# A change to a kernel

A Trainium2 kernel in Tile. Each change is traced through the code before it is run; then its result is given, and at the end why.

## The inputs

From the reference program:

~~~python
D_MODEL = 1024
BATCH = 1
SEQ = 1024
DEPTH = 2
DEC_BATCH = 8
DEC_SEQ = 4
PAST_LEN = 8192
PAGE_SIZE = 128
D_MIX = D_MODEL
D_POOL = D_MIX // 4
D_CONV = D_MIX // 4
D_MLA = D_MIX - D_POOL - D_CONV
POOL_WINDOWS = (2, 4, 8, 16)
POOL_GROUPS = len(POOL_WINDOWS)
POOL_GW = D_POOL // POOL_GROUPS
POOL_MAX = max(POOL_WINDOWS)
CONV_W = 3
N_HEADS = 4
V_DIM = D_MLA // N_HEADS
NOPE = 64
ROPE = 32
Q_LORA = 256
KV_LORA = 128
ROPE_THETA = 10000.0
QBLK = 128
EPS = 1e-6
NEG = -1e30
SM_SCALE = 1.0 / math.sqrt(NOPE + ROPE)
COL_WIDTHS = (D_POOL, D_POOL, D_CONV, D_CONV, D_CONV, D_CONV, Q_LORA, KV_LORA, ROPE, D_MLA)
D_IN = sum(COL_WIDTHS)
kernel_name = "hybrid_pool_conv_mla_decoder_step"
~~~

The reference program's inputs, by name, type and shape:

~~~text
x_prompt: float32 [1, 1024, 1024]
x_sample: float32 [8, 4, 1024]
cache_latent: float32 [2, 640, 128, 128]
cache_krope: float32 [2, 640, 128, 32]
state_pool: float32 [2, 8, 15, 256]
state_conv: float32 [2, 8, 2, 256]
page_table: int32 [8, 64]
c_prompt: float32 [1, 1024]
c_sample: float32 [8, 1024]
norm_g: float32 [2, 1024]
w_ada: float32 [2, 1024, 3072]
b_ada: float32 [2, 3072]
w_in: float32 [2, 1024, 2464]
pool_w: float32 [2, 4, 64, 64]
pool_scale: float32 [2, 256]
conv_w: float32 [2, 3, 256]
q_norm_g: float32 [2, 256]
w_uq: float32 [2, 256, 384]
qn_g: float32 [2, 64]
qr_g: float32 [2, 32]
kv_norm_g: float32 [2, 128]
kr_g: float32 [2, 32]
w_uk: float32 [2, 128, 256]
kn_g: float32 [2, 64]
w_uv: float32 [2, 128, 512]
w_out: float32 [2, 1024, 1024]
~~~

## The kernel

This version passes the check below. Parts that the changes do not touch are left out, as marked.

~~~python
import math
from contextlib import ExitStack
import numpy as np
import concourse.bass as bass
import concourse.tile as tile
from concourse import mybir
F32 = mybir.dt.float32
F32R = mybir.dt.float32r
BF16 = mybir.dt.bfloat16
I32 = mybir.dt.int32
AF = mybir.ActivationFunctionType
ALU = mybir.AluOpType
AX = mybir.AxisListType
PSUM = bass.MemoryType.PSUM
DRAM = bass.MemoryType.DRAM
D = 1024
SEQ = 1024
DEPTH = 2
NB = 8
NT = 4
NS = NB * NT
TOK = NS + SEQ
PAST = 8192
PAGE = 128
NPAGES = PAST // PAGE
NPOOL = 640
NH = 4
NOPE = 64
ROPE = 32
HD = NOPE + ROPE
EPS = 1e-6
# ... lines 32 to 34 left out
QW = 416
# ... lines 36 to 39 left out
KPC = 272
ADA = [o + 2 * c + i for c in range(4) for o in (8, 0) for i in range(2)] + list(range(16, 24))
def _build(nc, tc, a, ctx):
    v, s, g, te = nc.vector, nc.scalar, nc.gpsimd, nc.tensor
    s.preload_act_table_set("natural_log_exp_and_others")
    cp = ctx.enter_context(tc.tile_pool(name="cp", bufs=1))
# ... lines 46 to 48 left out
    dp = ctx.enter_context(tc.tile_pool(name="dp", bufs=1, space=DRAM))
    def slot(name):
        return big.tile([128, 4, TOK], F32, tag="B", name=name)
    def slot_r(name):
        return big.tile([128, 4, TOK], F32R, tag="B", name=name)
    def banks(stage):
        psum.close()
        pools.append((psum.enter_context(tc.tile_pool(name=f"pp{len(pools)}", bufs=1, space=PSUM, reuse_waits="tile")),
# ... lines 57 to 59 left out
        return pp.tile([128, 2, 512], F32, tag="kp", name=name, bufs=n)
# ... lines 61 to 66 left out
    def f(ap):
        return ap.bitcast(F32)
# ... lines 69 to 71 left out
        def tile(self, shape, *_, **__):
            n = int(np.prod(shape[1:]))
            x = self.t[0:shape[0], self.o:self.o + n]
            self.o += n
            if len(shape) == 3:
                x = x.rearrange("p (a b) -> p a b", a=shape[1])
            elif len(shape) == 4:
                x = x.rearrange("p (a b c) -> p a b c", a=shape[1], b=shape[2])
            return x
    def act(out, in_, func, **k):
        s.activation(out, in_, func, **k)
    def tt(out, x, y, op, e=None):
        (e or v).tensor_tensor(out, x, y, op)
    def mul(out, x, y, e=None):
        tt(out, x, y, ALU.mult, e)
    def add(out, x, y, e=None):
        tt(out, x, y, ALU.add, e)
    def sub(out, x, y, e=None):
        tt(out, x, y, ALU.subtract, e)
    def split(h, lo, src, e=None):
        s.copy(h, src)
        sub(lo, src, f(h), e)
# ... lines 94 to 104 left out
    cT = cp.tile([128, 8, 32], F32, name="cTt")
# ... lines 106 to 108 left out
    rep16, bmask, pq4 = part["rep16"][0:16], part["bmask"], part["pq4"]
# ... lines 110 to 112 left out
    epsT = cp.tile([128, 1], F32, name="epsT")
    v.memset(epsT, EPS)
    ones = cp.tile([128, 128], F32, name="ones")
    v.memset(ones, 1.0)
    negs = cp.tile([128, 128], F32, name="negs")
    v.memset(negs, -1.0)
    ident = cp.tile([128, 128], F32, name="ident")
    v.tensor_copy(ident, part["ident"])
    bmask16 = cp.tile([128, 2, 128], BF16, name="bmask16")
    v.tensor_copy(bmask16[:, 0], ident)
# ... lines 123 to 130 stand in the diff
    v.memset(poolw, 0.0)
    mod = [cp.tile([128, 24, 9], F32, name=f"mod{l}") for l in range(DEPTH)]
    us = cp.tile([128, 2, NB, 19], F32, name="us")
    vs = cp.tile([128, 2, NB, 6], F32, name="vs")
    def turn_f(out, in_):
        te.transpose(out, in_, ident)
    def rstd(out, ms, inv_n, tmp, e=None):
        e = e or v
        t0, t1 = tmp
        act(t0, ms, AF.Ln, scale=inv_n, bias=epsT)
        act(t0, t0, AF.Exp, scale=-0.5)
        mul(out, t0, t0, e)
        v.tensor_scalar(t1, ms, -0.5 * inv_n, -0.5 * EPS, ALU.mult, ALU.add)
        mul(out, out, t1, e)
        v.scalar_tensor_tensor(out, out, 1.5, t0, ALU.add, ALU.mult)
# ... lines 146 to 152 left out
    def proj(wts, xc, name):
        ps = [(ps2(name + "a"), ps1(name + "b")) for _ in wts]
        for k in range(8):
            hi, lo = xc(k)
# ... lines 157 to 166 left out
    def proj_chunk(o, wt, xc, c, ks=range(8)):
        for k in ks:
            hi, lo = xc(k)
# ... lines 170 to 172 left out
    def mm3(out, lh, ll, rh, rl, start=True, stop=True):
        te.matmul(out, lh, rh, start=start, stop=False)
        te.matmul(out, lh, rl, start=False, stop=False)
        te.matmul(out, ll, rh, start=False, stop=stop)
    with tc.tile_pool(name="sc", bufs=1, reuse_waits="tile") as pool:
# ... lines 178 to 182 left out
    def ada_load(l, n, step=8):
        w = slot(f"wada{l}_{n}").rearrange("p a b -> p (a b)")[:, 0:4096].rearrange("p (k n) -> p k n", k=8)
        for k in range(0, 8, step):
            nc.sync.dma_start(w[:, k:k + step], a["w_ada"][l, n][:, k:k + step])
        return w
# ... lines 188 to 203 left out
    def ada_copy(ps, pool, e=None):
        mg = pool.tile([128, TOK], F32, tag="un", name="adamg", bufs=4)[:, 0:512]
# ... lines 206 to 210 left out
    class P:
        pass
    def load_gains(l):
        r = P()
        t = cp.tile([128, 192], F32, tag="rows", name="rows")
        nc.sync.dma_start(t, a["rows"][l].to_broadcast([128, 192]))
        v.tensor_scalar_mul(t[:, 0:32], t[:, 0:32], SM)
        r.qr, r.kr, r.kv = t[:, 0:32], t[:, 32:64], t[:, 64:192]
        r.g = cp.tile([128, 1], F32, tag="gcol", name="gcol")
        v.memset(r.g, 1.0)
        gk = part["gqk"][0:NOPE, 2 * l:2 * l + 2]
        v.scalar_tensor_tensor(r.g[0:NOPE], gk[:, 0:1], SM, gk[:, 1:2], ALU.mult, ALU.mult)
        r.g3 = cp.tile([128, 3], F32, tag="gcol3", name="gcol3")
        g3 = part["gqk3"][:, 6 * l:6 * l + 6]
        v.scalar_tensor_tensor(r.g3, g3[:, 0:3], SM, g3[:, 3:6], ALU.mult, ALU.mult)
        add(r.g3, r.g3, part["isrope"])
        return r
    def load_small_w(l, r, wp, pool):
        w = pool.tile([128, 8, 128], F32, tag="wraw", name="wsmall", bufs=2).rearrange("p a b -> p (a b)")
        wq = w[:, 0:768].rearrange("p (c n) -> p c n", c=2)
        nc.sync.dma_start(wq, a["w_uq"][l])
        nc.sync.dma_start(w[:, 768:1024], a["w_uk"][l])
        for c in range(2):
# ... lines 234 to 242 stand in the diff
        split(r.wuv[:, 0], r.wuv[:, 1], w)
    def mla_norm(l, r, raw, pool):
        n = 9
        ms = pool.tile([128, n, 3], F32, tag="nms", name="nms")
        rs = pool.tile([128, n, 3], F32, tag="nrs", name="nrs")
        ta = pool.tile([128, n, 3], F32, tag="nta", name="nta")
        tb = pool.tile([128, n, 3], F32, tag="ntb", name="ntb")
        for m in range(0, n, 2):
            w = min(2, n - m)
            sq = pool.tile([128, TOK], F32, tag="un", name="nsq", bufs=4)[:, 0:w * QW].rearrange("p (n c) -> p n c", n=w)
            act(sq, raw[:, m:m + w, :], AF.Square)
            for i, (c0, c1) in enumerate(((0, 256), (256, 384), (384, 416))):
                v.tensor_reduce(ms[:, m:m + w, i:i + 1], sq[:, :, c0:c1], AX.X, ALU.add)
        for i, w in enumerate((256, 128, 32)):
            v.tensor_scalar_mul(ms[:, :, i], ms[:, :, i], 1.0 / w)
        rstd(rs, ms, 1.0, (ta, tb))
        ckv, kr = raw[:, :, 256:384], raw[:, :, 384:416]
# ... lines 260 to 272 left out
    def mla_turn(raw, m, cT_):
# ... lines 274 to 276 left out
        split(cT_[:, 0], cT_[:, 1], pc[:, 0:384], v)
    def mla_tile(l, r, raw, rc, m, pool, qk, cT_, nxt, vout=None):
        q, k = qk
        mul(k[:, :, NOPE:HD], raw[:, m, 384:416].unsqueeze(1).to_broadcast([128, NH, ROPE]),
            ones[:, 0:32].unsqueeze(1).to_broadcast([128, NH, ROPE]), g)
        pq = psm("qps")
        for c in range(2):
            sl = slice(c * 128, (c + 1) * 128)
            mm3(pq[:, 0:384], cT_[:, 0, sl], cT_[:, 1, sl], r.wuq[:, 0, c], r.wuq[:, 1, c], c == 0, c == 1)
# ... lines 286 to 288 left out
        sq = pool.tile([128, NH, HD], F32, tag="qsq", name="qsq")
        act(sq, pqv, AF.Square, scale=rq)
        ms = pool.tile([128, 3, NH], F32, tag="qms", name="qms")
        v.tensor_reduce(ms[:, 0, :].unsqueeze(2), sq[:, :, 0:NOPE], AX.X, ALU.add)
        v.tensor_reduce(ms[:, 2, :].unsqueeze(2), sq[:, :, NOPE:HD], AX.X, ALU.add)
# ... lines 294 to 300 stand in the diff
        act(sk, pkv, AF.Square)
        if vout is not None:
            yield
            yield
            pv = psm("vps")
            mm3(pv, cT_[:, 0, sl], cT_[:, 1, sl], r.wuv[:, 0], r.wuv[:, 1])
            s.copy(vout, pv)
        rs = pool.tile([128, 3, NH], F32, tag="qrs", name="qrs")
        ta = pool.tile([128, 3, NH], F32, tag="qta", name="qta")
        tb = pool.tile([128, 3, NH], F32, tag="qtb", name="qtb")
        v.tensor_reduce(ms[:, 1, :].unsqueeze(2), sk, AX.X, ALU.add)
        v.tensor_scalar_mul(ms[:, 2, :], ms[:, 2, :], NOPE / ROPE)
        rstd(rs, ms, 1.0 / NOPE, (ta, tb))
        bc = lambda i, w: rs[:, i, :].unsqueeze(2).to_broadcast([128, NH, w])
        mul(q[:, :, 0:NOPE], q[:, :, 0:NOPE], bc(0, NOPE))
        mul(k[:, :, 0:NOPE], k[:, :, 0:NOPE], bc(1, NOPE))
        x = q[:, :, NOPE:HD]
        mul(x, x, bc(2, ROPE))
# ... lines 319 to 329 left out
        for _ in range(4):
# ... lines 331 to 333 left out
    def prompt_prep(l, r, raw, rc, pool):
        qk = qk_tiles(r, pool)
        cT_ = r.wp.tile([128, 2, 384])
# ... lines 337 to 355 left out
    S = P()
    S.R = cp.tile([128, 132], F32, name="Rnew")
    S.mn = cp.tile([128, 1], F32, name="mnew")
    def sample_prep(l, r, raw, rc, pool):
        qk = qk_tiles(r, pool)
        cT_ = r.wp.tile([128, 2, 384])
# ... lines 362 to 386 left out
        S.qa = cp.tile([128, NB, NH, NT], F32, tag="qa", name="qa")
# ... lines 388 to 393 left out
        for j in range(4):
            q = slice(32 * j, 32 * j + 32)
            for h in range(NH):
                v.tensor_copy(BD[q, :, 16 * j + 4 * h:16 * j + 4 * h + 4],
                              pt[q, h * 128:h * 128 + NS].rearrange("p (b t) -> p b t", b=NB))
        pn = psm("newsc")
        for h in range(NH):
            te.matmul(pn[32 * h:32 * h + 32, 0:NS], qkT[:, 0, h, :], qkT[:, 1, h, :], start=True, stop=True)
# ... lines 402 to 404 left out
        v.tensor_reduce(S.mn, sn, AX.X, ALU.max)
        nb = pool.tile([128, 1], F32, tag="snb", name="snb")
        v.tensor_scalar_mul(nb, S.mn, -1.0)
        act(sn, sn, AF.Exp, bias=nb, accum_out=S.R[:, 128:129])
# ... lines 409 to 411 left out
        v.tensor_copy(pT, pt[0:NS, 0:128])
        pr = psm("Rn")
        te.matmul(pr[:, 0:128], pT, raw[0:NS, 0, 256:384], start=True, stop=True)
        v.tensor_copy(S.R[:, 0:128], pr[:, 0:128])
# ... lines 416 to 505 stand in the diff
                h.rs.rearrange("p n (h o) -> p (n h) o", o=1).to_broadcast([128, 128, NT]), g)
        def addrope(h):
            add(h.sc, h.sc, h.pr)
        def colmax(h):
            h.mx = keep.tile([128, 16], F32, tag="mx", name="mx", bufs=2)
            v.tensor_reduce(h.mx.unsqueeze(2), h.sc.rearrange("p (n r) -> p r n", r=16), AX.X, ALU.max)
        def maxT(h, u):
            h.pm = (psr if u == NU - 1 else psm)("pm")
            turn_f(h.pm[0:16, 0:128], h.mx)
            v.tensor_reduce(M[:, u:u + 1], h.pm[0:16, 0:128], AX.X, ALU.max)
        def bcast(h, u):
            te.transpose(h.pm[:, 128:144], M[:, u:u + 1].to_broadcast([16, 128]), ident[0:16, 0:16])
        def expo(h, u):
            scv = h.sc.rearrange("p (n r) -> p n r", r=16)
            sub(scv, scv, h.pm[:, 128:144].unsqueeze(1).to_broadcast([128, 32, 16]))
        def expo_act(h, u):
            act(pbuf[u % 2][:, 0:512], h.sc, AF.Exp)
        def rowsum(h, u):
            v.tensor_reduce(RS[:, u % 2, :, u // 2, :].unsqueeze(3),
                            pbuf[u % 2][:, 0:512].rearrange("p (n h t) -> p h t n", h=NH, t=NT), AX.X, ALU.add)
        def pv(h, u, q):
            p = pbuf[u % 2]
            if q == 0:
# ... lines 529 to 536 stand in the diff
        ada = [(0, 4), (0, 5)] + [(1, n) for n in range(5)] if l == 0 else []
        A = P()
        def ada_step(u, q):
            c, odd = divmod(u, 2)
# ... lines 541 to 639 stand in the diff
            colmax(h)
            yield
            maxT(h, u)
            yield
            bcast(h, u)
# ... lines 645 to 650 left out
            yield
            for i in range(8):
                pv(h, u, i)
            pvend(h, u)
# ... lines 655 to 661 stand in the diff
        yield from tail
        yield
        ps = psm("R")
        rs = pool.tile([128, 276], F32, tag="Rsum", name="Rsum")
        pr, pm = [rs[:, 0:130], rs[:, 130:260]], rs[:, 260:276]
        for hf in range(2):
            o = ps[:, 130 * hf:130 * hf + 130]
            for b in range(NB):
                te.matmul(o[:, 0:128], selb[:, 28 - 4 * b:156 - 4 * b], O[:, 2 * b + hf, :],
                          start=(b == 0), stop=(b == NB - 1))
            te.matmul(o[:, 128:130], RS[:, hf].rearrange("p h b t -> p (h b t)"), ones[:, 0:2],
                      start=True, stop=True)
        te.matmul(ps[:, 260:276], rep16, M, start=True, stop=True)
        v.tensor_copy(rs, ps[:, 0:276])
        yield
        mm = pool.tile([128, 16], F32, tag="mm", name="mm")
        mul(mm, pm, bmask)
# ... lines 679 to 686 left out
        v.tensor_scalar_mul(acc, S.R[:, 0:129], wt[:, 2:3])
        for hf in range(2):
            v.scalar_tensor_tensor(acc, pr[hf][:, 0:129], wt[:, hf:hf + 1], acc, ALU.mult, ALU.add)
# ... lines 690 to 698 left out
        v.tensor_copy(aT, pt[:, 0:128])
        yield
        yield
        py = psr("yms")
# ... lines 703 to 714 stand in the diff
            SRC[h, 0] = t[0:HD, 0:2 * SEQ].rearrange("p (i t) -> p i t", i=2)
            for c in range(HD * h // 128, (HD * h + HD - 1) // 128 + 1):
                d0, d1 = max(128 * c, HD * h), min(128 * c + 128, HD * h + HD)
                nc.sync.dma_start(SRC[h, 0][d0 - HD * h:d1 - HD * h], qscr[l][d0 - 128 * c:d1 - 128 * c, :, c, :])
        def load_v(h, t):
            SRC[h, 1] = t[:, 2 * SEQ:3 * SEQ].rearrange("p (k c) -> p k c", k=8)
            nc.sync.dma_start(SRC[h, 1], vscr[l][:, :, h * 128:(h + 1) * 128])
        def qk_part(h, part, e):
            if part == 0:
                QK[h] = slot_r(f"qkT{h}")
            i, c = part // 2, slice(512 * (part % 2), 512 * (part % 2) + 512)
            hi, lo, src = QK[h][0:HD, 2 * i, c], QK[h][0:HD, 2 * i + 1, c], SRC[h, 0][:, i, c]
            if e is s:
                s.copy(hi, src)
            else:
                mul(hi, src, ones[0:HD, 0:1].to_broadcast([HD, 512]), e)
            sub(lo, src, f(hi), g)
        def v_part(h, part):
            if not vrs:
                vrs.append(flat(slot_r("VR"), 4096).rearrange("p (b i k c) -> p b i k c", b=2, i=2, k=8))
            VR[h] = vr = vrs[0][:, h % 2]
            k = slice(4 * part, 4 * part + 4)
# ... lines 737 to 753 stand in the diff
            if x >= len(tiles):
                return
            h, i = tiles[x]
            qk = QK[h]
            t = st[x] = P()
# ... lines 759 to 761 left out
            qs = slice(i * 128, (i + 1) * 128)
            cuts = [(0, n)] if n <= 512 else [(0, nh), (nh, n)]
            for c, (c0, c1) in enumerate(cuts):
                last = c1 == n
                w = slice(c0, max(c1, 256))
                mm3(sp[:, c, 0:w.stop - c0], qk[0:HD, 0, qs], qk[0:HD, 1, qs], qk[0:HD, 2, w], qk[0:HD, 3, w], True, not last)
                if last:
                    te.matmul(sp[:, c, c1 - c0 - 128:c1 - c0], bmask16[:, 0], bmask16[:, 1], start=False, stop=True)
            t.sp = sp[:, 0:len(cuts), 0:nh]
        def maxi(x):
# ... lines 772 to 774 left out
            t.mx = cp.tile([128, 2], F32, tag="pmx", name="pmx", bufs=6)
# ... lines 776 to 783 left out
                t.p = pool.tile([128, SEQ], F32, tag="P", name="P", bufs=4)
# ... lines 785 to 788 left out
        def denom(x):
            mx = dgs[x] = st[x].mx
# ... lines 791 to 814 left out
        gates = []
# ... lines 816 to 821 left out
        def pv(x, half):
# ... lines 823 to 826 left out
            po = st[x].po
# ... lines 828 to 835 left out
        def gate():
            while gates:
                h, c, po = gates.pop()
                mul(mixM[:, h, c], po[:, 0:256], mixM[:, h, c])
                mul(mixM[:, h, c], po[:, 256:512], mixM[:, h, c])
        mx = {}
        def mix_split(k, c=slice(0, TOK), e=g):
            if k // 2 not in mx:
                mx[k // 2] = slot_r(f"mx{l}_{k // 2}")
            m = mx[k // 2]
            split(m[:, 2 * (k % 2), c], m[:, 2 * (k % 2) + 1, c], mixA[:, k, c] if k < 4 else mixM[:, k - 4, c], e)
        w0 = []
        halves = (slice(0, TOK // 2), slice(TOK // 2, TOK))
        MIX = {13: (0, 0), 14: (0, 1), 15: (1, 0), 16: (1, 1), 17: (4, 0), 18: (4, 1), 19: (5, 0), 20: (5, 1),
               24: (2, 0), 25: (2, 1), 26: (3, 0), 27: (3, 1)}
        kst = ExitStack()
        keep = kst.enter_context(tc.tile_pool(name=f"sk{l}", bufs=1, side="right", reuse_waits="tile"))
        with tc.tile_pool(name=f"sa{l}", bufs=1, reuse_waits="tile") as pool:
            banks("cache")
# ... lines 855 to 861 stand in the diff
            expo(0, P0)
            scores(1)
            maxi(1)
            expo(1, P0)
            next(fin)
# ... lines 867 to 874 stand in the diff
                y, hh = x % 8, x // 8
# ... lines 876 to 881 stand in the diff
                expo(x + 2, P0)
                turn_split(x, 1)
                denom(x)
                gate()
                maxi(x + 3)
                if x % 2 and x > 3:
                    next(fin, None)
                if x > 1:
                    pv(x - 1 - x % 2, x % 2)
# ... lines 891 to 903 stand in the diff
                if x in MIX:
                    mix_split(MIX[x][0], halves[MIX[x][1]])
                if x == 25:
                    nc.sync.dma_start(src[:, 0:SEQ], a["w_out"][l, 0].rearrange("p k c -> p (k c)"))
                if x == 27:
                    mixA = None
# ... lines 910 to 913 left out
            for i in range(2):
                pv(len(tiles) - 1, i)
            gate()
            mix_split(7, e=v)
# ... lines 918 to 923 stand in the diff
    CHUNKS = [slice(n * CH, (n + 1) * CH) for n in range(3)]
    def sumsq(acc, x, k, pool):
        q = pool.tile([128, TOK], F32, tag="un", name="sqk", bufs=4) if k else acc
        act(q, x, AF.Square)
        if k:
            add(acc, acc, q, g if k < 6 else v)
    def sumsq_first(acc, xT, pool):
        ps = ms_tiles((ps1("ms0"), ps1("ms1"), ps2("ms2")[:, 0]))
        new = lambda: pool.tile([128, TOK], F32, tag="un", name="sqk", bufs=4)
        for k in range(6):
            q = acc if k == 1 else new()
            act(q, xT(k), AF.Square)
# ... lines 936 to 938 left out
            elif k % 2 == 0:
# ... lines 940 to 954 left out
    def norm_x(ps, acc, pool, then):
        rsx = pool.tile([128, TOK], F32, tag="un", name="rsx", bufs=4)
        ta = pool.tile([128, TOK], F32, tag="un", name="rta", bufs=4)
        def step(i, j):
            c = CHUNKS[i]
            t0, t2 = ta[:, c], acc[:, c]
# ... lines 961 to 971 left out
    def h_fused(l, xT, hT, k, rsx, c, e=None):
# ... lines 973 to 975 left out
        hi, lo = hT[k // 2][:, 2 * (k % 2), c], hT[k // 2][:, 2 * (k % 2) + 1, c]
        m = 4 * (k // 2) + k % 2
        A, Sh = mod[l][:, m, :], mod[l][:, m + 2, :]
# ... lines 979 to 992 left out
    def h_chunk(l, xT, hT, k, c):
# ... lines 994 to 997 left out
        A, Sh = mod[l][:, m, :], mod[l][:, m + 2, :]
# ... lines 999 to 1005 left out
    def h_low(xT, hT, k, cuts):
        hi, lo = hT[k // 2][:, 2 * (k % 2)], hT[k // 2][:, 2 * (k % 2) + 1]
# ... lines 1008 to 1040 left out
        for p, dst in ps:
# ... lines 1042 to 1051 left out
    def branch_a(l, i, hc, wts, mixA, pool):
        cv = vecs[l]
        u = pool.tile([128, TOK], F32, tag="un", name="u", bufs=4)
        for p, dst in proj1(wts(f"u{i}"), hc, "u"):
# ... lines 1056 to 1065 left out
        bufs = [(sa, ss[:, 0]), (sb, ss[:, 1])]
        cur = (u, U)
        w = 1
        lo, hi = slice(0, 64), slice(64, 128)
# ... lines 1070 to 1091 left out
        for p, dst in pieces(pa, pb):
# ... lines 1093 to 1096 left out
        for p, dst in proj1(wts(f"hc{i}"), hc, "hc"):
            s.copy(dst(vv), p)
        for p, dst in proj1(wts(f"cg{i}"), hc, "cg"):
# ... lines 1100 to 1118 left out
        for p, dst in proj1(wts(f"bg{i}"), hc, "bg"):
# ... lines 1120 to 1123 left out
    def weight_pools(l):
        st = ExitStack()
        return (st, st.enter_context(tc.tile_pool(name=f"wp{l}", bufs=1, reuse_waits="tile")),
                st.enter_context(tc.tile_pool(name=f"un{l}", bufs=1, reuse_waits="tile")))
# ... lines 1128 to 1130 left out
    for l in range(DEPTH):
# ... lines 1132 to 1138 left out
        with tc.manual_schedule():
            if l == 0:
# ... lines 1141 to 1144 left out
                wada = {0: ada_load(0, 0, 4)}
# ... lines 1146 to 1150 left out
            else:
# ... lines 1152 to 1157 left out
                ms = lambda i, x, start=True, stop=True: te.matmul(ps[i], negs, x[:, CHUNKS[i]], start=start, stop=stop)
# ... lines 1159 to 1173 left out
                gates = last = mx = w0 = wt = xo = None
# ... lines 1175 to 1179 left out
                mg = {3: ada_copy(gp, up, v)}
# ... lines 1181 to 1188 left out
            if l == 0:
                mg = {}
                keep_warm(4)
                mg[0] = ada_begin(0, 0, wada.pop(0), up, psr("adaps"))
                ada_end(0, 0, mg.pop(0), psm("adapt"))
                keep_warm(10)
                zmw = [split_w(w, wpool) for w in zmr]
                zmr = None
                wqr = {i: load_wq(l, wpool, i) for i in range(2)}
# ... lines 1198 to 1203 stand in the diff
                for j, i in parts:
                    pa, pb = zmp[j]
                    for n in chunks:
                        o, c = (pa[:, 0, 0:CH], pa[:, 1, 0:CH], pb[:, 0:CH])[n], CHUNKS[n]
                        te.matmul(o, zmw[j][:, i // 2, k, :], (lo if i == 1 else hi)[:, c],
                                  start=(k == 0 and i == 0), stop=(k == 7 and i == 1))
            fused = (0, 1, 2, 3, 5) if l else (1,)
            def scale(ks):
                for k in ks:
                    if k not in fused:
                        c = CHUNKS[2] if l and k in EARLY else slice(0, TOK)
                        mul(xT(k)[:, c], xT(k)[:, c], rsx[:, c], g)
# ... lines 1216 to 1229 left out
            for n in range(4):
# ... lines 1231 to 1249 left out
                if n == 0:
# ... lines 1251 to 1257 left out
                    else:
                        hi = ((0, 0), (1, 0), (0, 2), (1, 2))
# ... lines 1260 to 1279 left out
            mixM = slot("mixM")
# ... lines 1281 to 1283 left out
            for m in range(9):
                c0 = 0 if m == 0 else NS + 128 * (m - 1)
                ps = (psr, psm)[m]("rawps") if m < 2 else ps2("rawps")[:, 0, :]
                for k in range(8):
                    hi, lo = hc(k)
# ... lines 1289 to 1294 left out
            if l == 0:
                for i in range(DEPTH):
                    v.tensor_scalar(idx[i], ptr_i, 4.0, pq4[:, i:i + 1], ALU.mult, ALU.add)
# ... lines 1298 to 1300 left out
        for i in range(2):
            for j in range(2):
                q = slice(64 * j, 64 * j + 64)
# ... lines 1304 to 1309 left out
        def preps():
            yield from sample_prep(l, r, raw, rc, up)
            yield from prompt_prep(l, r, raw, rc, up)
        background.append(preps())
# ... lines 1314 to 1329 stand in the diff
        xos = []
        wst, wpool, up = weight_pools(l + 1)
        mc = lambda k: (mx[k // 2][:, 2 * (k % 2)], mx[k // 2][:, 2 * (k % 2) + 1])
        for j in range(8):
            for i in range(j, min(j + 2, 8)) if j == 6 else [j] * (j < 7):
                xo = up.tile([128, TOK], F32, tag="un", name="xo", bufs=4)
                nc.sync.dma_start(xo, a["xT"][:, i, :] if l == 0 else xscr[:, i, :])
                xos.append(xo)
            xo = xos.pop(0)
            wt = w0[:, 1] if j == 7 else load_w(a["w_out"][l, j], wpool) if j else w0[:, 0]
            if j == 1:
                split(w0[:, 1, 0], w0[:, 1, 1], load_raw(a["w_out"][l, 7], wpool), g)
            if l + 1 < DEPTH:
                if j % 4 == 0:
                    xn.append(slot(f"xn{l}_{j}"))
# ... lines 1345 to 1370 left out
            def end(i, final=l + 1 == DEPTH):
# ... lines 1372 to 1378 left out
                if i == 0:
                    last.sq = up.tile([128, TOK], F32, tag="un", name="sqk", bufs=4)
# ... lines 1381 to 1394 left out
def _consts():
# ... lines 1396 to 1406 left out
    c["dmask"] = np.where(np.arange(128)[None, :] <= np.arange(128)[:, None], 0.0, NEG).astype(f32)
    r = np.arange(128) % NS
    k = np.arange(NS)
    ok = (r[:, None] // NT == k[None, :] // NT) & (k[None, :] % NT <= r[:, None] % NT)
    c["nmask"] = np.where(ok, 0.0, NEG).astype(f32)
    sel = np.zeros((128, 156), f32)
    rep = np.zeros((16, 128), f32)
# ... lines 1414 to 1418 left out
    c["selb"], c["rep16"] = sel, np.concatenate([rep, np.zeros((112, 128), f32)])
    c["bmask"] = (r[:, None] // NT == np.arange(2 * NB)[None, :] // 2).astype(f32)
    rc = np.zeros((128, 2, 16), f32)
    for i in range(2):
        for j in range(2):
# ... lines 1424 to 1430 stand in the diff
    x = np.concatenate([i["x_sample"].reshape(NS, D), i["x_prompt"].reshape(SEQ, D)], axis=0)
    col = lambda w: w.reshape(8, 128, w.shape[1]).transpose(1, 0, 2)
    d["xT"] = col(x.T)
    d["cT"] = col(np.concatenate([i["c_prompt"], i["c_sample"]], axis=0).T)
    vec, rows = [], []
    for l in range(DEPTH):
        t = lambda n: i[n][l].reshape(-1, 128).T
        vec.append(np.concatenate([t("norm_g"), t("b_ada")[:, ADA], t("pool_scale"), t("conv_w"), t("q_norm_g")], axis=1))
        rows.append(np.concatenate([i[n][l] for n in ("qr_g", "kr_g", "kv_norm_g")])[None])
    d["rows"] = np.stack(rows)
    c = _consts()
    gqk = np.concatenate([np.stack([i["qn_g"][l], i["kn_g"][l]], axis=1) for l in range(DEPTH)], axis=1)
    c["gqk"] = np.concatenate([gqk, np.zeros((128 - NOPE, 2 * DEPTH), np.float32)])
    rows = lambda x: np.tile(np.concatenate([x, np.zeros(ROPE, np.float32)]), NH).reshape(3, 128).T
    c["gqk3"] = np.concatenate([rows(i[n][l]) for l in range(DEPTH) for n in ("qn_g", "kn_g")], axis=1)
    d["vec"], c["cT"] = np.concatenate(vec, axis=1), d.pop("cT")
    d["cpt"] = np.concatenate([c[n].reshape(128, -1) for n in CPT], axis=1)
    d["cpk"] = np.concatenate([c[n].reshape(128, -1) for n in CPK], axis=1)
    w = i["w_ada"].reshape(DEPTH, 8, 128, 24, 128)[:, :, :, ADA]
    d["w_ada"] = w.reshape(DEPTH, 8, 128, 6, 512).transpose(0, 3, 2, 1, 4)
    w = i["w_in"].reshape(DEPTH, 8, 128, -1)
    cols = [COL0[c[:2] if c[0] != "u" else "u"] + 128 * int(c[-1]) for c in COLT]
    d["w_in"] = np.stack([w[..., c:c + 128].transpose(0, 2, 1, 3) for c in cols], axis=1)
    d["w_q"] = w[..., 1536:1536 + QW].reshape(DEPTH, 8, 128, 4, 104).transpose(0, 3, 2, 1, 4)
    d["w_uq"] = i["w_uq"].reshape(DEPTH, 2, 128, NH * HD).transpose(0, 2, 1, 3)
    d["w_uk"] = i["w_uk"]
    d["w_ukT"] = i["w_uk"].reshape(DEPTH, 128, NH, NOPE).transpose(0, 3, 2, 1)
    d["w_uv"] = i["w_uv"]
    d["w_out"] = i["w_out"].reshape(DEPTH, 8, 128, 8, 128).transpose(0, 3, 2, 1, 4)
# ... lines 1460 to 1471 stand in the diff
    "newlat": (DEPTH, TOK, 128),
    "newkr": (DEPTH, TOK, ROPE),
    "newpool": (DEPTH, 2, 128, 15 * (1 + NB)),
    "newconv": (DEPTH, 2, 128, 2 * (1 + NB)),
}
# ... lines 1477 to 1484 left out
def kernel(**inputs):
    import concourse.bacc as bacc
    from concourse.bass_utils import run_bass_kernel_spmd
    i = {n: np.asarray(x) for n, x in inputs.items()}
# ... lines 1489 to 1493 left out
    lat, kr = r["out_newlat"], r["out_newkr"]
# ... lines 1495 to 1498 left out
    cp, cs = state(r["out_newconv"], 2)
# ... lines 1500 to 1507 left out
~~~

## The check

Each version is built for the chip and then run in the instruction-level simulator with its race detector on. The run must end, and the outputs must be finite and agree with the reference within bounds. A version can fail by a data race, a semaphore race, a deadlock, NaN or inf, wrong values, a read of memory that it has not written, or a refusal by the build. The simulator fills memory that was never written with NaN and refuses most reads of bytes that still belong to an earlier tile. Tile gives a tile its slot at its first write; tiles of one tag take their slots in the order in which the code first writes them, while other ready work may be reordered; a deadlock over slots is found when the kernel is built.

## Change 1, to the kernel above

~~~diff
--- before.py
+++ after.py
@@ -123,8 +123,8 @@
     v.tensor_copy(bmask16[:, 1], part["dmask"])
     ptr_i = cp.tile([128, 2 * NB], I32, name="ptr")
     idx = [cp.tile([128, 2 * NB], I32, name=f"idx{l}") for l in range(DEPTH)]
-    WKR = cp.tile([128, 2, 256], F32R, name="WKR")
-    WK = [cp.tile([128, KPC], F32, name=f"WK{i}") for i in range(2)]
+    pgt = cp.tile([1, 2 * NB * 32], I32, name="pgt")
+    WUK = cp.tile([128, 2, KPC], F32R, name="WUK")
     BD = cp.tile([128, NB, 64], F32, name="BD")
     v.memset(BD, 0.0)
     poolw = cp.tile([128, 2, 128], F32, name="poolw")
@@ -234,9 +234,7 @@
             v.tensor_scalar_mul(wq[:, c, :], wq[:, c, :], vecs[l][:, 40 + c:41 + c])
         r.wuq = wp.tile([128, 2, 2, 384])
         split(r.wuq[:, 0], r.wuq[:, 1], wq)
-        split(WKR[:, 0], WKR[:, 1], w[:, 768:1024])
-        for i in range(2):
-            v.tensor_copy(WK[i][:, 0:256], w[:, 768:1024])
+        split(WUK[:, 0, 0:256], WUK[:, 1, 0:256], w[:, 768:1024])
         w = pool.tile([128, 8, 128], F32, tag="wraw", name="wuvraw", bufs=2).rearrange("p a b -> p (a b)")[:, 0:512]
         nc.sync.dma_start(w, a["w_uv"][l])
         r.wuv = wp.tile([128, 2, 512])
@@ -294,7 +292,7 @@
         yield
         pk = psr("kps")
         sl = slice(256, 384)
-        mm3(pk[:, 0:256], cT_[:, 0, sl], cT_[:, 1, sl], WKR[:, 0], WKR[:, 1])
+        mm3(pk[:, 0:256], cT_[:, 0, sl], cT_[:, 1, sl], WUK[:, 0, 0:256], WUK[:, 1, 0:256])
         pkv = pk[:, 0:256].rearrange("p (h d) -> p h d", h=NH)
         s.copy(k[:, :, 0:NOPE], pkv)
         sk = pool.tile([128, NH, HD], F32, tag="qsq", name="ksq")[:, :, 0:NOPE]
@@ -416,90 +414,120 @@
         yield
     NU = 2 * NB
     NSTEP = 8
+    NTAU = NU * NSTEP
+    THREE = (1, 3, 5, 7)
+    AHEAD, CAST = 5, 3
     def sample_attn(l, keep, pool, warm):
         O = keep.tile([128, NU, 128], F32, tag="O", name="O")
         RS = keep.tile([128, 2, NH, NB, NT], F32, tag="RS", name="RS")
         M = keep.tile([16, NU], F32, tag="M", name="M")
         pbuf = [keep.tile([128, 528], F32, tag=f"p{i}", name=f"p{i}") for i in range(2)]
+        WK = [pool.tile([128, KPC], F32, tag=f"WK{i}", name=f"WK{i}") for i in range(2)]
+        WKR = [WUK, pool.tile([128, 2, KPC], F32R, tag="WKR", name="WKR")]
         H = {}
-        krs, halves = [], []
-        def rows(u, dst, src):
-            off = bass.IndirectOffsetOnAxis(ap=idx[l][:, u:u + 1], axis=0)
-            g.indirect_dma_start(out=dst, out_offset=None, in_=a[src], in_offset=off)
-        def gather_c(u):
-            if u < NU:
-                h = H[u] = P()
-                h.b = u // 2
-                h.latc = flat(slot(f"latc{l}_{u}"), 4096)
-                rows(u, h.latc, "latc")
-        def gather_n(u):
+        krs, sums = [], []
+        numbers = []
+        def pages(tau):
+            if tau >= NTAU:
+                return
+            u, q = divmod(tau, NSTEP)
+            if q == 0:
+                H[u] = P()
+                H[u].b, H[u].pg = u // 2, []
             h = H[u]
-            h.lat = flat(slot(f"lat{l}_{u}"), 4096)
-            rows(u, h.lat, "lat")
+            if q % 4 == 0:
+                h.pg.append(flat(slot(f"pg{l}_{u}_{q}"), 4096).rearrange("p (n x) -> p n x", n=16))
+            if q % 2 == 0:
+                _, values = nc.values_load_multi_w_load_instructions(
+                    pgt[0:1, 4 * tau:4 * tau + 8], engines=[mybir.EngineType.SP], min_val=0, max_val=NPOOL - 1,
+                    skip_runtime_bounds_check_because="entries of the page table are numbers of pages of the pool")
+                numbers[:] = values
+            for i in range(4):
+                nc.sync.dma_start(h.pg[q // 4][:, 4 * (q % 4) + i, :],
+                                  a["pages"][l][bass.ds(numbers.pop(0), 1)].rearrange("o p x -> p (o x)"))
         def gather_kr(u):
             if u < NU:
                 if not krs:
                     krs.append(slot("krs"))
-                H[u].kr = krs[0][:, u % 4, 0:1024]
-                rows(u, H[u].kr, "kr")
+                H[u].kr = krs[0][:, u % 2, 0:1024]
+                off = bass.IndirectOffsetOnAxis(ap=idx[l][:, u:u + 1], axis=0)
+                g.indirect_dma_start(out=H[u].kr, out_offset=None, in_=a["kr"], in_offset=off)
         def new_wk(b):
             if b < NB:
-                v.tensor_copy(WK[b % 2][:, 256:KPC], S.qa[:, b].rearrange("p h t -> p (h t)"))
-        def T(tau):
-            if tau >= NU * NSTEP:
-                return
-            h, q = H[tau // NSTEP], tau % NSTEP
-            h.lT = getattr(h, "lT", {})
-            h.lT[q] = pool.tile([128, 512], F32, tag="lT", name="lT", bufs=4)
-            v.transpose(h.lT[q], h.latc[:, 512 * q:512 * q + 512])
-            if q == NSTEP - 1:
-                h.latc = None
+                qa, w = S.qa[:, b].rearrange("p h t -> p (h t)"), WKR[b % 2]
+                v.tensor_copy(WK[b % 2][:, 256:KPC], qa)
+                split(w[:, 0, 256:KPC], w[:, 1, 256:KPC], qa)
+        def turned(h, q):
+            return h.pg[q // 4][:, 4 * (q % 4):4 * (q % 4) + 4, 0:128]
+        def cast(tau):
+            u, q = divmod(tau, NSTEP)
+            if tau < NTAU and q in THREE:
+                h = H[u]
+                h.hl = getattr(h, "hl", {})
+                hi = pool.tile([128, 4, 128], F32R, tag="hi", name="hi", bufs=3)
+                lo = pool.tile([128, 4, 128], F32R, tag="lo", name="lo", bufs=3)
+                s.copy(hi, turned(h, q))
+                sub(lo, turned(h, q), f(hi), g)
+                h.hl[q] = hi, lo
         def K(h, q, j):
             if q == 0 and j == 0:
                 h.nope = keep.tile([128, 32, NH, NT], F32, tag="nope", name="nope", bufs=3)
                 h.ms = keep.tile([128, 32, NH], F32, tag="ms", name="ms", bufs=2)
             if j == 0:
                 h.sq = pool.tile([128, 4, 256], F32, tag="sq", name="sq", bufs=3)
-            wk = WK[h.b % 2]
+            wk, wr = WK[h.b % 2], WKR[h.b % 2]
             kp = ps2("kproj")
-            lT = h.lT[q]
             for i in range(2):
                 t = 2 * j + i
-                sl = slice(t * 128, (t + 1) * 128)
-                te.matmul(kp[:, i, 0:KPC], lT[:, sl], wk, start=True, stop=True)
+                if q in THREE:
+                    hi, lo = h.hl[q]
+                    mm3(kp[:, i, 0:KPC], hi[:, t], lo[:, t], wr[:, 0], wr[:, 1])
+                else:
+                    te.matmul(kp[:, i, 0:KPC], turned(h, q)[:, t], wk, start=True, stop=True)
+            if q in THREE and j:
+                h.hl.pop(q)
             act(h.sq[:, 2 * j:2 * j + 2, :], kp[:, :, 0:256], AF.Square)
             return kp
         def nope(h, q, j, kp):
             t0 = 4 * q + 2 * j
-            s.copy(h.nope[:, t0:t0 + 2].rearrange("p n h t -> p n (h t)"), kp[:, :, 256:KPC])
-        def tree(h, q):
-            sv = h.sq.rearrange("p n (h x d) -> p (n h) x d", h=NH, x=2)
-            t32 = pool.tile([128, 16, 32], F32, tag="t32", name="t32", bufs=3)
-            add(t32, sv[:, :, 0, :], sv[:, :, 1, :], g)
-            halves.append((h, q, t32))
+            dst = h.nope[:, t0:t0 + 2].rearrange("p n h t -> p n (h t)")
+            if q in THREE:
+                s.copy(dst, kp[:, :, 256:KPC])
+            else:
+                v.tensor_copy(dst, kp[:, :, 256:KPC])
+        def add_up(h, q):
+            x = h.sq.rearrange("p n (h d) -> p (n h) d", h=NH)
+            if q not in THREE:
+                t32 = pool.tile([128, 16, 32], F32, tag="t32", name="t32", bufs=2)
+                add(t32, x[:, :, 0:32], x[:, :, 32:64], g)
+                x = t32
+            sums.append((h, q, x))
         def red():
-            h, q, t32 = halves.pop(0)
-            v.tensor_reduce(h.ms[:, 4 * q:4 * q + 4, :].rearrange("p n (h o) -> p (n h) o", o=1), t32, AX.X, ALU.add)
+            h, q, x = sums.pop(0)
+            v.tensor_reduce(h.ms[:, 4 * q:4 * q + 4, :].rearrange("p n (h o) -> p (n h) o", o=1), x, AX.X, ALU.add)
         def krT(h, c):
-            t = pool.tile([128, 512], F32, tag="krT", name="krT", bufs=2)
-            v.transpose(t, h.kr[:, 512 * c:512 * c + 512])
-            h.krT = getattr(h, "krT", []) + [t]
+            h.krT = krs[0][:, 2, 0:1024]
+            v.transpose(h.krT.rearrange("p (x t) -> p t x", x=32)[:, 16 * c:16 * c + 16],
+                        h.kr[:, 512 * c:512 * c + 512].rearrange("p (t r) -> p t r", r=ROPE))
         def rope(h, c):
             if c == 0:
                 h.pr = (psr if h is H.get(NU - 1) else psm)("ropesc")
-            for k in range(4):
-                o = 64 * (4 * c + k)
-                te.matmul(h.pr[:, o:o + 64], h.krT[c][:, 128 * k:128 * k + 128], BD[:, h.b, :], start=True, stop=True)
+            for k in range(4 * c, 4 * c + 4):
+                te.matmul(h.pr[:, 64 * k:64 * k + 64], h.krT[:, 128 * k:128 * k + 128], BD[:, h.b, :], start=True, stop=True)
         def lnexp(h):
             h.t0 = keep.tile([128, 32, NH], F32, tag="ta", name="ta", bufs=2)
+            h.rs = keep.tile([128, 32, NH], F32, tag="rs", name="rs", bufs=2)
             act(h.t0, h.ms, AF.Ln, scale=1.0 / NOPE, bias=epsT)
             act(h.t0, h.t0, AF.Exp, scale=-0.5)
-        def newton(h):
-            h.rs = keep.tile([128, 32, NH], F32, tag="rs", name="rs", bufs=2)
-            mul(h.rs, h.t0, h.t0)
-            v.tensor_scalar(h.ms, h.ms, -0.5 / NOPE, -0.5 * EPS, ALU.mult, ALU.add)
-            mul(h.rs, h.rs, h.ms)
-            v.scalar_tensor_tensor(h.rs, h.rs, 1.5, h.t0, ALU.add, ALU.mult)
+            act(h.rs, h.t0, AF.Square)
+        def newton(h, e=g):
+            e.tensor_scalar(h.ms, h.ms, -0.5 / NOPE, -0.5 * EPS, ALU.mult, ALU.add)
+            mul(h.rs, h.rs, h.ms, e)
+            if e is v:
+                v.scalar_tensor_tensor(h.rs, h.rs, 1.5, h.t0, ALU.add, ALU.mult)
+            else:
+                e.tensor_scalar_add(h.rs, h.rs, 1.5)
+                mul(h.rs, h.rs, h.t0, e)
         def scale(h):
             h.sc = h.nope.rearrange("p n h t -> p (n h t)")
             mul(h.sc.rearrange("p (n t) -> p n t", t=NT), h.nope.rearrange("p n h t -> p (n h) t"),
@@ -529,8 +557,10 @@
                 h.po = (psm if u == NU - 2 else psr)("po")
             for j in range(4):
                 t = 4 * q + j
-                te.matmul(h.po[32 * j:32 * j + 32, 0:128], p[:, 16 * t:16 * t + 32], h.lat[:, t * 128:(t + 1) * 128],
+                te.matmul(h.po[32 * j:32 * j + 32, 0:128], p[:, 16 * t:16 * t + 32], h.pg[t // 16][:, t % 16, 128:256],
                           start=(q == 0), stop=(q == 7))
+            if q == 7:
+                h.pg = None
         def pvend(h, u):
             v.tensor_copy(O[:, u, :], h.po[:, 0:128])
             H.pop(u)
@@ -541,99 +571,103 @@
             if c >= len(ada):
                 return
             if not odd:
-                if q == 3:
-                    A.w = ada_load(*ada[c])
+                if q == 0:
+                    A.w = flat(slot(f"wada{c}"), 4096).rearrange("p (k n) -> p k n", k=8)
+                nc.sync.dma_start(A.w[:, q], a["w_ada"][ada[c]][:, q])
             elif q == 4:
                 A.ps = psr("adaps")
                 ada_mm(A.w, A.ps, range(8))
                 A.w = None
             elif q == 5:
-                A.mg = pool.tile([128, 512], F32, tag="adamg", name="adamg")
+                A.mg = krs[0][:, 3, 0:512]
                 s.copy(A.mg, A.ps)
             elif q == 6:
                 ada_end(*ada[c], A.mg, psr("adapt"))
-        gather_c(0)
-        gather_c(1)
+        for tau in range(AHEAD):
+            pages(tau)
         gather_kr(0)
-        gather_kr(1)
+        add(WK[0][:, 0:256], f(WUK[:, 0, 0:256]), f(WUK[:, 1, 0:256]))
+        v.tensor_copy(WK[1][:, 0:256], WK[0][:, 0:256])
+        v.tensor_copy(WKR[1][:, :, 0:256], f(WUK[:, :, 0:256]))
         new_wk(0)
-        T(0)
-        T(1)
-        T(2)
+        for tau in range(CAST):
+            cast(tau)
         new_wk(1)
         for i in range(2):
             v.memset(pbuf[i][:, 512:528], 0.0)
-        for tau in range(NSTEP * NU):
+        for tau in range(NTAU):
             u, q = divmod(tau, NSTEP)
             h, pu = H[u], u - 1
             hp, hpp = H.get(pu), H.get(u - 2)
-            T(tau + 3)
+            pages(tau + AHEAD)
             kp = K(h, q, 0)
+            cast(tau + CAST)
             nope(h, q, 0, kp)
-            if tau > 1:
+            if q % 2 == 0 and sums:
                 red()
             if hp is not None:
                 if q < 2:
                     krT(hp, q)
-                elif q == 2:
-                    newton(hp)
+                    if q == 1:
+                        lnexp(hp)
                 elif q == 4:
                     addrope(hp)
-                elif q == 5:
-                    colmax(hp)
+                elif q == 6:
+                    maxT(hp, pu)
+                elif q == 7:
+                    bcast(hp, pu)
             kp = K(h, q, 1)
-            tree(h, q)
+            add_up(h, q)
             nope(h, q, 1, kp)
+            if q % 2:
+                red()
             if hp is not None:
                 if q == 1:
-                    lnexp(hp)
+                    newton(hp)
                 elif q in (2, 3):
                     rope(hp, q - 2)
                     if q == 2:
                         scale(hp)
-                elif q == 6:
-                    maxT(hp, pu)
+                elif q == 4:
+                    colmax(hp)
                 elif q == 7:
-                    bcast(hp, pu)
                     expo(hp, pu)
             if hpp is not None:
                 if q == 0:
                     expo_act(hpp, u - 2)
-                elif q == 3:
+                elif q == 1:
                     rowsum(hpp, u - 2)
+                elif q == 2:
                     for i in range(8):
                         pv(hpp, u - 2, i)
-                elif q == 4:
+                elif q == 3:
                     pvend(hpp, u - 2)
                     hpp = None
-            if q == 5:
-                gather_n(u)
-                gather_c(u + 2)
-            elif q == 7:
-                gather_kr(u + 2)
+            if q == 3:
+                gather_kr(u + 1)
             if u == NU - 1 and q in (4, 6):
                 krT(h, q // 2 - 2)
             ada_step(u, q)
-            if q == 4 and u % 2 == 1 and u // 2 + 2 < NB + 1 and u > 1:
+            if q == 4 and u % 2 == 1 and 1 < u < NU - 1:
                 new_wk(u // 2 + 1)
             warm(u, q)
         def tail():
             u = NU - 1
             h, hp = H[u], H[u - 1]
             red()
-            red()
-            krs.clear()
             expo_act(hp, u - 1)
             lnexp(h)
             rope(h, 0)
             rope(h, 1)
+            h.kr = h.krT = A.mg = None
+            krs.clear()
             rowsum(hp, u - 1)
             for i in range(8):
                 pv(hp, u - 1, i)
             pvend(hp, u - 1)
             hp = None
             yield
-            newton(h)
+            newton(h, v)
             scale(h)
             yield
             addrope(h)
@@ -655,7 +689,7 @@
             h = None
             yield
         return O, M, RS, tail()
-    def finish(l, sample, pool, mixM):
+    def finish(l, sample, pool, gates):
         O, M, RS, tail = sample
         wv = pool.tile([128, 512], F32, tag="wuvs", name="wuvs")
         nc.sync.dma_start(wv, a["w_uv"][l])
@@ -703,12 +737,12 @@
         for h in range(NH):
             te.matmul(py[:, h * NS:(h + 1) * NS], wv[:, h * 128:(h + 1) * 128], aT[:, h * NS:(h + 1) * NS],
                       start=True, stop=True)
+        mixM = gates()
         mul(mixM[:, :, 0:NS], py[:, 0:128].rearrange("p (h t) -> p h t", h=NH), mixM[:, :, 0:NS])
     def flat(t, n):
         return t.rearrange("p a b -> p (a b)")[:, 0:n]
-    QKQ, VQ = ((14, 6), (14, 7), (15, 1), (15, 3)), ((15, 6), (15, 7))
     QORDER = ((0, 1, 2, 3, 6, 7, 4, 5), (6, 7, 0, 1, 2, 3, 4, 5), (6, 7, 0, 1, 2, 3, 4, 5), (6, 7, 4, 5, 0, 1, 2, 3))
-    def prompt_attn(l, mixM, mixA):
+    def prompt_attn(l):
         QK, VR, SRC = {}, {}, {}
         vrs = []
         def load_qk(h, t):
@@ -737,17 +771,17 @@
             split(vr[:, 0, k], vr[:, 1, k], SRC[h, 1][:, k], g)
         first = []
         def warm(u, q):
-            if (u, q) == (13, 6):
+            if (u, q) == (14, 7):
                 first.append(slot("src0"))
                 load_qk(0, flat(first[0], 3 * SEQ))
                 load_v(0, flat(first[0], 3 * SEQ))
-            elif (u, q) in QKQ:
-                qk_part(0, QKQ.index((u, q)), s)
-            elif (u, q) in VQ:
-                v_part(0, VQ.index((u, q)))
-                if (u, q) == VQ[1]:
-                    first.clear()
-                    SRC.clear()
+            elif u == 15 and q in (3, 5, 6, 7):
+                qk_part(0, (3, 5, 6, 7).index(q), s)
+        def warm_v():
+            for i in range(2):
+                v_part(0, i)
+            first.clear()
+            SRC.clear()
         tiles = [(h, i) for h in range(NH) for i in QORDER[h]]
         st = {}
         def scores(x):
@@ -855,7 +889,8 @@
             sample = sample_attn(l, keep, pool, warm)
             banks("main")
         with tc.tile_pool(name=f"pa{l}", bufs=1, reuse_waits="tile") as pool:
-            fin = finish(l, sample, pool, mixM)
+            mixM = None
+            fin = finish(l, sample, pool, lambda: mixM)
             P0 = [flat(slot("P0"), 4 * SEQ)]
             scores(0)
             maxi(0)
@@ -867,8 +902,12 @@
             scores(2)
             maxi(2)
             src = pool.tile([128, 3 * SEQ], F32, tag="src", name="src")
+            warm_v()
             load_qk(1, src)
             load_v(1, src)
+            mixM = slot("mixM")
+            for h in range(NH):
+                nc.sync.dma_start(mixM[:, h, :], mscr[l][:, 4 + h, :])
             PTs = [flat(slot_r("PT0"), 4096), pool.tile([128, 4096], F32R, tag="PT1", name="PT1")]
             PTs = [t.rearrange("p (i k q) -> p i k q", i=2, k=8) for t in PTs]
             for x in range(len(tiles)):
@@ -876,6 +915,10 @@
                 if x == 10:
                     kst.close()
                     P0 = kst.enter_context(tc.tile_pool(name=f"pp{l}", bufs=1, side="right", reuse_waits="tile"))
+                if x == 8:
+                    mixA = slot("mixA")
+                    for i in range(4):
+                        nc.sync.dma_start(mixA[:, i, :], mscr[l][:, i, :])
                 turn(x)
                 scores(x + 3)
                 turn_split(x, 0)
@@ -891,13 +934,14 @@
                 if x % 2 == 0 or x <= 3:
                     next(fin, None)
                 if hh + 1 < NH:
-                    if y < 4:
-                        qk_part(hh + 1, y, s)
-                    elif y < 6:
-                        v_part(hh + 1, y - 4)
-                    if y == 3 and hh + 2 < NH:
+                    z = y if hh else y - 2
+                    if 0 <= z < 4:
+                        qk_part(hh + 1, z, s)
+                    elif 4 <= z < 6:
+                        v_part(hh + 1, z - 4)
+                    if z == 3 and hh + 2 < NH:
                         load_qk(hh + 2, src)
-                    if y == 5 and hh + 2 < NH:
+                    if z == 5 and hh + 2 < NH:
                         load_v(hh + 2, src)
                 elif y == 4:
                     QK.clear()
@@ -918,6 +962,7 @@
             kst.close()
         return mx, flat(w0[0], 4 * SEQ).rearrange("p (j i k c) -> p j i k c", j=2, i=2, k=8)
     xscr = dp.tile([128, 8, TOK], F32, name="xscr")
+    mscr = [dp.tile([128, 8, TOK], F32, name=f"mscr{l}") for l in range(DEPTH)]
     qscr = [dp.tile([128, 2, 3, SEQ], F32, name=f"qscr{l}") for l in range(DEPTH)]
     vscr = [dp.tile([128, 8, 512], F32, name=f"vscr{l}") for l in range(DEPTH)]
     EARLY = (4, 6)
@@ -1198,6 +1243,7 @@
                 wada[3] = ada_load(0, 3)
                 nc.sync.dma_start(cpk, a["cpk"])
                 nc.sync.dma_start(ptr_i, a["ptr"])
+                nc.sync.dma_start(pgt, a["pgt"])
             zmp = [(ps2("zma"), ps1("zmb")) for _ in range(2)]
             def zm(k, *parts, chunks=range(3)):
                 hi, lo = hc(k)
@@ -1314,16 +1360,22 @@
         mixA = slot("mixA")
         for h in range(2, NH):
             silu(proj1(zmw[h - 2], hc, "zm"), up, "zm", mixM[:, h, :])
+        for h in range(NH):
+            nc.sync.dma_start(mscr[l][:, 4 + h, :], mixM[:, h, :])
+        mixM = None
         for i in range(2):
             branch_a(l, i, hc, wts, mixA, up)
+            nc.sync.dma_start(mscr[l][:, i, :], mixA[:, i, :])
         for i in range(2):
             branch_b(l, i, hc, wts, mixA, up)
+            nc.sync.dma_start(mscr[l][:, 2 + i, :], mixA[:, 2 + i, :])
         while background:
             tick()
+        mixA = None
         r.wp = r.wuq = r.wuv = r.spare = None
         wst.close()
         with tc.manual_schedule():
-            mx, w0 = prompt_attn(l, mixM, mixA)
+            mx, w0 = prompt_attn(l)
         if l + 1 < DEPTH:
             accp, acc = open_acc(l + 1)
             gates, xn = [], []
@@ -1424,7 +1476,7 @@
             rc[64 * j:64 * j + 64, i, :] = 1.0 / np.minimum(np.arange(16) + 1, WINDOWS[i][j])
     c["rcnt"] = rc
     c["isrope"] = (np.arange(NH * HD) % HD >= NOPE).astype(f32).reshape(3, 128).T
-    c["pq4"] = (np.arange(128)[:, None] // 32 + np.arange(DEPTH)[None, :] * NPOOL * 4).astype(f32)
+    c["pq4"] = (np.arange(128)[:, None] % 4 + np.arange(DEPTH)[None, :] * NPOOL * 4).astype(f32)
     return c
 def _layout(i):
     d = {}
@@ -1460,12 +1512,12 @@
     d["pool_w"] = i["pool_w"]
     d["spool"] = i["state_pool"].reshape(DEPTH, NB, 15, 2, 128).transpose(0, 4, 3, 1, 2)
     d["sconv"] = i["state_conv"].reshape(DEPTH, NB, 2, 2, 128).transpose(0, 4, 3, 1, 2)
-    d["ptr"] = np.tile(i["page_table"].reshape(2 * NB, NPAGES // 2).T, (4, 1))
-    lat = i["cache_latent"].reshape(DEPTH, NPOOL, 32, 4, 128)
-    d["lat"] = lat.transpose(0, 1, 3, 2, 4).reshape(DEPTH * NPOOL * 4, 4096)
-    d["latc"] = lat.reshape(DEPTH, NPOOL, PAGE, 4, 32).transpose(0, 1, 3, 2, 4).reshape(DEPTH * NPOOL * 4, 4096)
-    kr = i["cache_krope"].reshape(DEPTH, NPOOL, 8, 4, 4, ROPE)
-    d["kr"] = kr.transpose(0, 1, 3, 2, 4, 5).reshape(DEPTH * NPOOL * 4, 1024)
+    table = i["page_table"].reshape(2 * NB, NPAGES // 2)
+    d["pgt"] = table.reshape(1, -1)
+    d["ptr"] = np.repeat(table.reshape(2 * NB, 8, 4).transpose(2, 1, 0).reshape(32, 2 * NB), 4, axis=0)
+    lat = i["cache_latent"]
+    d["pages"] = np.concatenate([lat.transpose(0, 1, 3, 2), lat], axis=3)
+    d["kr"] = i["cache_krope"].reshape(DEPTH * NPOOL * 4, 1024)
     return d
 _OUTS = {
     "yT": (D, TOK),
~~~

### Trace

**Step 1. Hunks.**
- cp pool: WKR and WK[0..1] leave; pgt [1,512] I32 and WUK [128,2,272] F32R enter.
- load_small_w, mla_tile: the split weight goes to WUK[:, :, 0:256] and is read there.
- sample_attn: page DMAs into slots "pg" (tag B), local WK/WKR, hi/lo casts, sq/t32 sums, kr and its transpose in planes of `krs`, newton on GpSimd, ada weights in eighths, a new phase order.
- tail, finish: one red, newton on v, mixM from `gates()`.
- prompt_attn: warm times, warm_v, reloads of mixM and mixA from mscr.
- Outer code: mscr, the pgt load, spills of mixM/mixA.
- Constants and layout: pq4, pgt, ptr, pages, kr.

**Step 2. Page data.** `pages` concatenates lat transposed (partition = latent column, x = token) with lat (partition = token, x = column), giving [128,256] per page. `a["pages"][l][ds(n,1)]` becomes [128,256] and fills `h.pg[q//4][:, 4*(q%4)+i]`. Sixteen of these make 4096 elements, within 4*1056 = 4224. K takes `0:128` as lhsT, with contraction over the latent; pv takes `128:256`, with contraction over tokens. Both orientations are right.

**Step 3. Do the page numbers run out or slip?** The prologue runs tau 0..4. At 0, 2 and 4 it loads eight values from pgt[4tau:4tau+8]; after tau 4, four remain. Loop tau 0 calls pages(5), which pops those four. pages(6) loads 24:32. The last load is tau 126, 504:512, which is in bounds. pgt is filled in the l == 0 block. The interior of the values-load helper is not printed.

**Step 4. Rope order.** ptr at partition p: p//4 = 8r+j selects table entry 4j+r, and pq4 adds p%4 plus the layer offset. Partition 32r+4j+m thus holds page 4j+r, tokens 32m..32m+31. The 32x32 block transposes at token t write krT[32r+d, 32x+t] with x = 4j+m, so the column is 128j+32m+t. The slice 128k is page group 4k..4k+3, and with BD it yields column 64k+16r, i.e. page 4k+r. nope uses t0 = 4q+2j, also the plain page number. The orders agree. One slice now needs both transpose calls: q 0 and 1 precede rope at q 2. For u = 15 the calls come at q 4 and 6, before the tail. The strided 3-D output still consists of 32-element groups of four bytes.

**Step 5. krs planes.** gather_kr(u+1) at q 3 overwrites plane (u+1)%2, which held kr(u-1), read at (u,0) and (u,1). Plane 2 is krT, read by rope through q 3 and rewritten at the earliest at (15,4). Plane 3 is A.mg, 512 elements. H[u+1] exists, since pages(tau+5) creates it in the same iteration at q 3.

**Step 6. Sums.** tau 0 appends 0. tau 1 appends 1 and reduces 0. tau 2 reduces 1, then appends 2. tau 7 reduces 6; tau 8 reduces 7, before lnexp at (u,1). In the tail one entry is left and one `red()` remains. For odd q, x has 64 columns and is reduced whole; for even q halves are added first. Both are complete.

**Step 7. Can H attributes pin too many sq tiles?** At (u,2) the list still holds sq of q 1, while H[u-1].sq and H[u-2].sq are referenced and a new one is written. If references held slots, that would be four against bufs=3. The old code kept every `h.lT[q]`, eight per unit, with bufs=4, and `ms` of u-2, u-1 and u with bufs=2. Its pass shows that such attributes alone do not pin a rotating slot. By last access sq needs at most three. ms(u), first written at (u,1), lives beside ms(u-1) only. hi/lo: at even tau, tau+1 and tau+3 are live, two of three.

**Step 8. Slots of tag B.** Old peak: two latc, two lat, krs, ada weight, mixM and mixA make eight. New: at (u,0..2) pages of u-2, u-1 and u take six, plus krs and ada: eight. At (u,3) pv and pvend of u-2 have moved past the last read (pv is at q 2), so pages of u+1 take a freed slot. At (14,7): pages 13, 14, 15 (six), krs, src0: eight, ada having ended at u = 13. At (15,3) QK0 makes seven. P0 before the first next(fin): pages 14 and 15, krs, src0, QK0, P0, eight. That next(fin) frees krs and pages 14. VR, mixM, PT0 and QK1 at x = 2 reach at most eight. At x = 8 pages 15 and QK0 (last scored at x = 4) are gone, and mixA fits. No order cycle appears.

**Step 9. Key weights.** WK[0] = hi+lo, and WK[1] and WKR[1] are copied, before K. new_wk(b) at u = 3, 5, ..13 writes parity b%2 while the other parity is being read. For b even it touches WUK[:, :, 256:272], outside mla_tile's slice. mm3 moves 272 columns inside one 512-column bank. F32R operands all come from writes into F32R tiles.

**Step 10. PSUM.** psm: pr q 2 to 4, pm q 6 to 7. psr: po q 2 to 3, ada q 4 to 5, adapt q 6. Tail: pr(15) on psr, po(14) on psm. No overlap is held across a needed write. nope's v.tensor_copy may read PSUM. The new GpSimd work (sub of pages, newton) has SBUF operands only, as the Trainium skill's PSUM page demands.

**Step 11. Chain per unit.** lnexp (q 1, act Square writes rs), newton (q 1), scale (q 2), rope (q 2 and 3), addrope then colmax (q 4), maxT (q 6), bcast then expo (q 7), expo_act (next q 0), rowsum (1), pv (2), pvend (3). Each follows its producer. pbuf[u%2] is last read at q 2, two units before its rewrite.

**Step 12. Spills.** mixM planes 0..3 go to mscr 4..7 after the last silu; mixA planes i and 2+i go out after branch_a and branch_b. mscr is a pool tile, so the reloads depend on these writes. mixM is set after one next(fin), while `gates()` lies beyond several yields. mixA returns at x = 8, and the first mix_split of k < 4 is x = 13. The Trainium skill's DMA page says queue order does not order dependent DMAs; here Tile's tracked dependencies on the mscr tiles supply the semaphore waits.

**Step 13. Space.** cp: out 2048+2176 = 4224 B, in 2048+2176 = 4224 B, equal. sa pool: out 8192 (lT) + 4096 (krT) + 2048 (one t32) + 2048 (adamg) = 16384; in 2176+2176+12288 = 16640. Growth is 256 B per partition. The total cannot be formed from the printed lines.

**Step 14. Weighing.** No printed line yields a fault. What remains is possible rather than certain: 256 B more in the sa pool, the strided transpose output, and the register loads on SP. The riskiest new access is the reuse of page slots at (u,3), closed by pv of u-2 at q 2. The version is expected to pass.

Verdict before the run: it passes the check (chance of passing: 76 in 100).

### Result

The version read memory that it had not written, or went out of bounds.

~~~text
RuntimeError: Attempt to read data for sbuf tensor qkT1_8364 (id: 689) accessed memory that's potentially conflicting with
  - src0_7941 (line 51, 
~~~

## Trying a fix

A read of `qkT1_8364` met bytes still belonging to `src0_7941`; the message is cut after "(line 51, ". `QORDER[1]` begins with 6, so tile 8 is head 1, block 6, and `scores(x + 3)` reads it at x = 5. It needs keys 0 to 895, hence planes 2 and 3 beyond column 512, which only `qk_part(1, 3, s)` writes. The change's `z = y if hh else y - 2` puts that part at x = 5 too, but after the scores. Those bytes of the slot freed by `src0` are therefore unwritten. All four parts must precede x = 5. Delaying them by one iteration, not two, supplies this and keeps QK1 behind PT0. Later heads finish at y = 3, before y = 5; head 0 finishes in `warm`; V parts precede their `pv`. The slip occurs nowhere else in print.

~~~diff
--- before.py
+++ after.py
@@ -935,5 +935,5 @@
                     next(fin, None)
                 if hh + 1 < NH:
-                    z = y if hh else y - 2
+                    z = y if hh else y - 1
                     if 0 <= z < 4:
                         qk_part(hh + 1, z, s)
~~~

Parts 0 to 3 now fall at x = 1 to 4, before `scores(8)` at x = 5. QK1 takes its slot one iteration earlier, when two pages of unit 15, QK0, P0, VR, mixM and PT0 are live: eight with QK1, the same count as at x = 2. The last reads of `src0` stand earlier, in `warm_v`. Head 1's V parts move to x = 5 and 6, ahead of x = 10. A later fault may still have been hidden. Chance of passing: 86 in 100.

The patched version passed the check.

The run confirms the pass with head 1's four key and query parts at x = 1 to 4; the patched version was not run on a chip. The patch cures the fault. It gives up one iteration of the delay that the change gave head 1. Moving the `qk_part` call above `scores(x + 3)` was another way, and was not tried; `scores(x + 3)` itself has to stay above `maxi(x + 3)`. The try's sentence that all four parts must precede x = 5 is too strict. Part 0 holds queries 0 to 511, which tile 10 (head 1, block 0) is the first to read, at x = 7. Parts 1 to 3 have to come before `scores(8)`, and may do so within x = 5. That QK1 stays behind PT0, and the forecast's count of eight, rest partly on left-out lines.

## Why change 1 failed

The rule comes from the code: a matmul issued before the copy that fills its operand reads whatever the slot held. Before the change `y < 4` had the last part done at x = 3, two iterations before the first prefetched read.

A chip would be harmed too (not run): Tile orders the later write behind the read. The scores would come from leftover bytes: `src0` data in the high key plane, and older contents of the slot in the low one, since `src0` fills only 3072 elements.

The trace in hindsight. No step examined `z = y if hh else y - 2`. Step 1 lists for prompt_attn only "warm times, warm_v, reloads" and drops the delay. Step 8 comes closest: it counts "QK1 at x = 2" and says QK0 is "last scored at x = 4". It treated QK1 as a slot to fit and never asked when its four parts are complete, although its own number implies that head 1 is scored from x = 5. Setting that beside the times of the parts, and noting which call stands first in the iteration, shows the miss.

Step 14's "No printed line yields a fault" is therefore false. The byte counts of step 13 recount correctly, and the slot sums of step 8 do not bear on this failure.

To carry over. When a change delays the pieces that fill a tile inside a software-pipelined loop, compare the iteration that writes each piece with the first prefetched read of that piece, here in `scores(x + 3)`, including their order within one iteration.
